# A change to a kernel

A Trainium2 kernel in raw Bass. Each change is traced through the code before it is run; then its result is given, and at the end why.

## The inputs

From the reference program:

~~~python
D_MODEL = 2048
BATCH = 1
SEQ = 256
DEPTH = 2
DEC_BATCH = 8
DEC_SEQ = 8
PAST_LEN = 2048
PAGE_SIZE = 128
N_MIXERS = 2
N_POOL_LAYERS = (DEPTH + 1) // 2
N_MLSTM_LAYERS = DEPTH // 2
POOL_WINDOWS = (2, 4, 8, 16)
N_POOL_GROUPS = len(POOL_WINDOWS)
POOL_GROUP_DIM = D_MODEL // N_POOL_GROUPS
POOL_BUF = max(POOL_WINDOWS) - 1
MLSTM_HEADS = 4
QK_DIM = D_MODEL // 2
V_DIM = D_MODEL
QK_HEAD_DIM = QK_DIM // MLSTM_HEADS
V_HEAD_DIM = V_DIM // MLSTM_HEADS
MLSTM_IN_DIM = 2 * QK_DIM + 2 * V_DIM + 2 * MLSTM_HEADS
CHUNK = 64
GATE_CAP = 15.0
D_FF = 4 * D_MODEL
EPS = 1e-6
kernel_name = "hybrid_pool_mlstm_decoder_step"
_drawn_inputs = setup_inputs
def setup_inputs(seed: int = 0) -> dict:
    key = jax.random.key(seed)
    ks = jax.random.split(key, 20)
    nrm = jax.random.normal
    f32 = jnp.float32
    b_i = 0.1 * nrm(ks[10], (N_MLSTM_LAYERS, MLSTM_HEADS), f32)
    b_f = jnp.linspace(3.0, 6.0, MLSTM_HEADS, dtype=f32)[None, :] + 0.1 * nrm(ks[11], (N_MLSTM_LAYERS, MLSTM_HEADS), f32)
    return {
        "x_prompt": nrm(ks[0], (BATCH, SEQ, D_MODEL), f32),
        "x_sample": nrm(ks[1], (DEC_BATCH, DEC_SEQ, D_MODEL), f32),
        "state_pool": nrm(ks[2], (N_POOL_LAYERS, DEC_BATCH, POOL_BUF, D_MODEL), f32),
        "state_mlstm_C": 0.05 * nrm(ks[3], (N_MLSTM_LAYERS, DEC_BATCH, MLSTM_HEADS, QK_HEAD_DIM, V_HEAD_DIM), f32),
        "state_mlstm_n": 0.1 * nrm(ks[4], (N_MLSTM_LAYERS, DEC_BATCH, MLSTM_HEADS, QK_HEAD_DIM), f32),
        "state_mlstm_m": nrm(ks[5], (N_MLSTM_LAYERS, DEC_BATCH, MLSTM_HEADS), f32),
        "norm_mix": 1.0 + 0.02 * nrm(ks[6], (DEPTH, D_MODEL), f32),
        "norm_ffn": 1.0 + 0.02 * nrm(ks[7], (DEPTH, D_MODEL), f32),
        "norm_final": 1.0 + 0.02 * nrm(ks[8], (D_MODEL,), f32),
        "pool_w": nrm(ks[9], (N_POOL_LAYERS, N_POOL_GROUPS, POOL_GROUP_DIM, POOL_GROUP_DIM), f32) * POOL_GROUP_DIM ** -0.5,
        "pool_scale": 1.0 + 0.02 * nrm(ks[12], (N_POOL_LAYERS, D_MODEL), f32),
        "mlstm_w_in": nrm(ks[13], (N_MLSTM_LAYERS, D_MODEL, MLSTM_IN_DIM), f32) * D_MODEL ** -0.5,
        "mlstm_b_gate": jnp.concatenate([b_i, b_f], axis=-1),
        "mlstm_head_norm": 1.0 + 0.02 * nrm(ks[14], (N_MLSTM_LAYERS, V_DIM), f32),
        "mlstm_w_out": nrm(ks[15], (N_MLSTM_LAYERS, V_DIM, D_MODEL), f32) * V_DIM ** -0.5,
        "ffn_w_up": nrm(ks[16], (DEPTH, D_MODEL, D_FF), f32) * D_MODEL ** -0.5,
        "ffn_w_down": nrm(ks[17], (DEPTH, D_FF, D_MODEL), f32) * D_FF ** -0.5,
    }
def setup_inputs(seed=0):
    import zlib
    import numpy as np
    out = dict(_drawn_inputs(seed))
    spreads = {}
    factors = {}
    for name, (base, spread) in spreads.items():
        noise = np.random.default_rng([zlib.crc32(name.encode()), seed]).standard_normal(out[name].shape)
        drawn = base * np.exp(spread * noise) if base else spread * noise
        out[name] = __import__('jax').numpy.asarray(drawn.astype(out[name].dtype))
    for name, factor in factors.items():
        out[name] = (out[name] * factor).astype(out[name].dtype)
    return out
~~~

## The kernel

This version passes the check below. Parts that the changes do not touch are left out, as marked.

~~~python
from contextlib import ExitStack
import numpy as np
import concourse.bass as bass
from concourse import mybir
F32 = mybir.dt.float32
F32R = mybir.dt.float32r
ACT = mybir.ActivationFunctionType
ALU = mybir.AluOpType
P = 128
D = 2048
KT = D // P
TP, NSEQ, TS = 256, 8, 8
NS = NSEQ * TS
T = TP + NS
TT = 3
ROWS = (P, P, NS)
EPS = 1e-6
RING = 4
# ... lines 19 to 27 left out
NEAR = PAD - TS
B0, B1, BS, BP = 0, P + 16, 2 * P + 16, 2 * P + 16 + NS
B_ALL = BP + NS
HEADS, DK, DV = 4, 256, 512
# ... lines 32 to 34 left out
GP = 32
# ... lines 36 to 39 left out
R_NEGM, R_E, R_WI, R_DEC, R_WK, R_ALL = 0, T, 2 * T, 2 * T + NS, 2 * T + NS + 16, 3 * T + NS + 16
# ... lines 41 to 70 left out
def between(h, c):
    if c == 0:
        return ("num", h, 0)
    if c == 1:
        return ("updp", h, 0)
    pieces = [("turn", h + 1, t) for t in range(TT)] + [None, ("score", h + 1, 0)]
    return pieces[c - 2] if h + 1 < HEADS and c - 2 < len(pieces) else None
def fill_list():
    out = [("cols", 0, 0)] + [("turn", 0, t) for t in range(TT)] + [("score", 0, 0)]
    for h in range(HEADS):
        for b in range(NSEQ):
            out += [between(h, b)] if between(h, b) else []
            out.append(("upd", h, b))
# ... lines 84 to 89 stand in the diff
ITEM = {it: n for n, it in enumerate(ITEMS)}
def c_slot(h, b):
    return (ITEM[h, b] + 3) % C_SLOTS
def c_loads(h, b):
    n = ITEM[h, b]
    return sum(1 for m in range(n % C_SLOTS, n + 1, C_SLOTS) if ITEMS[m][1] != "prompt")
def c_stores(h, b):
    return ITEM[h, b] // C_SLOTS + 1
# ... lines 98 to 100 left out
def bc(ap, shape):
    return ap.unsqueeze(1).broadcast_to(shape)
def build(nc, A, O):
    with ExitStack() as ctx:
# ... lines 105 to 109 left out
        def sem(name):
            return ctx.enter_context(nc.semaphore(name))
# ... lines 112 to 117 left out
        ones = one[:, 0:1].broadcast_to([P, P])
        causal = sb("causal", [P, P])
        causal_s = sb("causal_s", [P, NS])
        seqmask = sb("seqmask", [P, TT, 1 + NSEQ])
# ... lines 122 to 167 left out
        with ExitStack() as r:
            kvp = sb("kvp", [P, 2, DV + DK], F32, r)
            kvs = sb("kvs", [P, DV + DK], F32, r)
            v3 = sb("v3", [P, 2, DV], F32R, r)
            k3 = sb("k3", [P, 2, DK], F32R, r)
# ... lines 173 to 180 left out
            eb = hs[:, 0:448]
# ... lines 182 to 190 left out
            cols = sb("cols", [P, 6, HEADS], F32, r)
            dect = sb("dect", [1 + NSEQ, HEADS], F32, r)
        negm, EW, dec_row = gate_row[:, R_NEGM:R_E], gate_row[:, R_E:R_DEC], gate_row[:, R_DEC:R_WK]
# ... lines 194 to 197 left out
        c_at = [cst[:, 0], cst[:, 1], cst[:, 2], w_raw[:, RING - 1]]
# ... lines 199 to 201 left out
        X = [ctx.enter_context(nc.psum_tensor(f"X{i}", [P, 512], F32)) for i in range(4)]
        x_in = [sem(f"x_in{t}") for t in range(TT)]
# ... lines 204 to 209 left out
        c_in = [sem(f"c_in{i}") for i in range(C_SLOTS)]
        c_out = [sem(f"c_out{i}") for i in range(C_SLOTS)]
# ... lines 212 to 230 left out
        pool_c = sem("pool_chain")
# ... lines 232 to 257 left out
        filled = sem("filled")
        drained = sem("drained")
        drained_a = sem("drained_a")
        eb_exp = sem("eb_exp")
        prep_ok = sem("prep_ok")
# ... lines 263 to 265 left out
        c_hi_ok = sem("c_hi_ok")
        c_lo_ok = sem("c_lo_ok")
# ... lines 268 to 274 stand in the diff
        v3_ok = sem("v3_ok")
        k3_hi_ok = sem("k3_hi_ok")
# ... lines 277 to 279 left out
        x2_turned = sem("x2_turned")
# ... lines 281 to 302 left out
        w_gate = A["mlstm_w_in"][0].rearrange("(k p) n -> p k n", p=P)[:, :, 2 * HEADS * DK + 2 * D:]
# ... lines 304 to 309 left out
        def tok(t):
            return slice(t * P, t * P + ROWS[t])
        def half_of(h):
            return slice(NS * (h % 2), NS * (h % 2) + NS)
        def quarter_of(h, g, n):
            q = (2 * (h % 2) + g + n) % 4
            return slice(q * GP, (q + 1) * GP)
# ... lines 317 to 328 left out
        def scan(eng, link, op):
            for n in range(8):
                w, a, b = 1 << n, scan_p[n % 2], scan_p[1 - n % 2]
                link(eng.tensor_tensor(b[:, P:], a[:, P:], a[:, P - w:P + TP - w], op))
# ... lines 333 to 337 left out
        def _(sp):
            parts = (slice(0, NC), slice(NC, D))
            near = slice(NS, NS + NSEQ * NEAR)
# ... lines 341 to 344 left out
            def gain_load(i, rows, at):
                sp.dma_start(gain[rows, at], A["mix_rows"][rows, at]).then_inc(gain_in[i], 16)
            def residual_load(g):
                sp.dma_start(hT[:, MT * g:MT * g + MT, :], A["x_cols"][:, MT * g:MT * g + MT, :]).then_inc(h_in[g], 16)
            for t in range(TT):
                src = A["x_prompt"][0, t * P:(t + 1) * P, :] if t < 2 else A["x_sample"].rearrange("b t d -> (b t) d")
                sp.dma_start(xrow[0:ROWS[t], t, :], src).then_inc(x_in[t], 16)
            gain_load(0, slice(0, NS), parts[0])
# ... lines 353 to 355 left out
            gain_load(1, slice(0, NS), parts[1])
# ... lines 357 to 364 left out
            gain_load(2, slice(P - GP, P), slice(0, D))
# ... lines 366 to 368 left out
            def state_load(h, b):
                n = ITEM[h, b]
                if n >= C_SLOTS:
                    sp.wait_ge(c_out[c_slot(h, b)], 16 * (c_stores(h, b) - 1))
                elif c_slot(h, b) == C_SLOTS - 1:
                    sp.wait_ge(w_lo_ok, chunk_no(S_QKV + 7, CH - 1) + 1)
# ... lines 375 to 385 stand in the diff
                if h < HEADS:
                    sp.wait_ge(w_lo_ok, chunk_no(S_O, a) - A_RING + 1)
# ... lines 388 to 415 left out
            for h in range(HEADS):
                for c in range(CH):
                    load_o(CH * h + c + A_RING)
                    for it in going:
                        if it + C_SLOTS < len(ITEMS) and ITEMS[it + C_SLOTS][1] != "prompt":
                            state_load(*ITEMS[it + C_SLOTS])
                    going = [ITEM[h, c]]
                    if c == 1:
                        state_store(h, "prompt")
                        going.append(ITEM[h, "prompt"])
                    state_store(h, c)
            for c in range(A_RING, CH):
                if c == RING - 1:
                    sp.wait_ge(c_out[C_SLOTS - 1], 16 * len(ITEMS) // C_SLOTS)
# ... lines 430 to 437 left out
            sp.dma_start(fin_gain, A["norm_final"].rearrange("(o d) -> o d", o=1)[:, D - NC:].broadcast_to([P, NC])).then_inc(fin_in, 16)
            for n, t in enumerate(LAST_TILES):
                rows = tok(t)
                sp.wait_ge(y_done, 2 * n + 1)
                sp.dma_start(O["y_last"][rows, :], yrow[0:ROWS[t], t, D - NC:]).then_inc(y_out, 16)
                sp.wait_ge(y_done, 2 * n + 2)
                sp.dma_start(O["y_first"][:, FT * rows.start:FT * rows.stop], yrow[:, t, 0:FT * ROWS[t]]).then_inc(y_out, 16)
            for i in range(C_SLOTS):
                sp.wait_ge(c_out[i], 16 * len(ITEMS) // C_SLOTS)
# ... lines 447 to 449 left out
            sp.wait_ge(y_out, 16 * 2 * TT)
        @block.gpsimd
        def _(pool):
            n_chain = [0]
            def link(ins):
                n_chain[0] += 1
                ins.then_inc(pool_c, 1)
                pool.wait_ge(pool_c, n_chain[0])
# ... lines 458 to 493 left out
            for at in (0, NS):
                rows = slice(at, at + NS)
# ... lines 496 to 498 left out
            for n in range(4):
                rows = slice(n * GP, (n + 1) * GP)
# ... lines 501 to 515 left out
            def squares(j, base, tiles=KT):
# ... lines 517 to 519 left out
                for k in range(tiles):
# ... lines 521 to 523 left out
                    pool.tensor_tensor(acc[:, :], acc[:, :], sqt[:, :], ALU.add).then_inc(ssq_ok, 1)
                    pool.wait_ge(ssq_ok, KT * j + k + 1)
            link(pool.memset(acc[:, :], 0.0))
            for k in range(KT):
                pool.wait_ge(sq_ok, k + 1)
                pool.tensor_tensor(acc[:, :], acc[:, :], sqt[:, :], ALU.add).then_inc(ssq_ok, 1)
# ... lines 530 to 572 left out
            scan(pool, link, ALU.add)
            link(pool.tensor_copy(nbrow[:, 0:TP], scan_p[0][:, P:]))
            link(pool.tensor_copy(seqs(nbrow), scan_s[1][:, :, 4:]))
            link(pool.tensor_scalar(grow[:, :], grow[:, :], CAP, None, ALU.mult))
            link(pool.tensor_tensor(grow[:, :], grow[:, :], nbrow[:, :], ALU.add))
# ... lines 578 to 580 left out
            link(pool.tensor_copy(scan_p[0][:, P:], grow[:, 0:TP]))
            pool.tensor_copy(scan_s[0][:, :, 4:], seqs(grow)).then_inc(g_ok, 1)
            pool.wait_ge(m_ok, 2)
            m0b = m0[:, :].unsqueeze(2).broadcast_to([HEADS, NSEQ, TS])
            last_s = seqs(mrow)[:, :, TS - 1]
            last_p = mrow[:, TP - 1:TP]
# ... lines 587 to 592 left out
            link(pool.tensor_tensor(gates[:, R_WK:R_WK + TP], grow[:, 0:TP], last_p.broadcast_to([HEADS, TP]), ALU.subtract))
            link(pool.tensor_tensor(seqs(gates, R_WK), seqs(grow),
                                    last_s.unsqueeze(2).broadcast_to([HEADS, NSEQ, TS]), ALU.subtract))
            link(pool.tensor_tensor(mnew[:, 0:1], last_p, nbrow[:, TP - 1:TP], ALU.subtract))
            link(pool.tensor_tensor(mnew[:, 1:], last_s, seqs(nbrow)[:, :, TS - 1], ALU.subtract))
            link(pool.memset(cols[:, :, :], 0.0))
# ... lines 599 to 605 left out
            def rows_of(h):
# ... lines 607 to 609 left out
                pool.dma_start(gate_row[:, :], head_gates[h:h + 1, :].broadcast_to([P, R_WK])).then_inc(rows_in, 16)
            pool.wait_ge(gates_exp, 1)
            pool.dma_start(head_gates, gates[:, 0:R_WK]).then_inc(rows_out, 16)
            pool.wait_ge(rows_out, 16)
            rows_of(0)
# ... lines 615 to 628 stand in the diff
                link(pool.tensor_tensor(s4, att(h), att(h), ALU.mult))
                link(pool.tensor_tensor(s4[:, 0:2], s4[:, 0:2], s4[:, 2:4], ALU.add))
                if h:
                    pool.wait_ge(x3_filled, X3_USES[f"ms{h - 1}"])
                pool.tensor_tensor(hss[:, :], s4[:, 0], s4[:, 1], ALU.add).then_inc(hss_ok, 1)
            def query(h, b):
                n, at = state_no(h, b), slice(b * TS, (b + 1) * TS)
                old = slice((b - 2) % NSEQ * TS, ((b - 2) % NSEQ + 1) * TS)
                pool.wait_ge(q2_ok, 2 * (h + 1))
                if n > 1:
# ... lines 639 to 645 stand in the diff
                    if h and b == 1:
# ... lines 647 to 654 stand in the diff
            pool.dma_start(O["n_sample"][0].rearrange("b h d -> b (h d)"), nrow[1:, :]).then_inc(outs, 16)
            pool.wait_ge(x3_filled, X3_USES["ms3"])
            pool.wait_ge(att_ok, HEADS)
# ... lines 658 to 662 left out
        def _(act):
            shift = [0] * RING
            def split(s, c):
# ... lines 666 to 672 left out
                act.activation(w_hi[:, c % RING], w_raw[:, c % RING], ACT.Copy).then_inc(w_hi_ok, 1)
            def split_o(a):
# ... lines 675 to 678 left out
                act.activation(w_hi[:, o_slot(a)], w_raw[:, o_slot(a)], ACT.Copy).then_inc(w_hi_ok, 1)
            def split_pool(n):
# ... lines 681 to 683 left out
                act.activation(w_hi[:, n % RING], w_raw[:, n % RING], ACT.Copy).then_inc(w_hi_ok, 1)
            def slab(s, after=None, mid=None, last=False):
                for i in range(CH):
# ... lines 687 to 690 left out
                    elif isinstance(s, int) and s == S_OUT and i == 0:
                        split(s, A_LEAD)
                        split(s, LEAD)
                    elif c < CH:
                        split(s, c)
                    elif not last:
# ... lines 697 to 726 left out
            def op_split(j, k, scale):
                act.activation(op_hi[:, k, :], hT[:, k, :], ACT.Copy, scale=scale).then_inc(op_hi_ok, 1)
            def d_hi(g):
                for i in range(MT):
# ... lines 731 to 733 left out
                    act.activation(a_hi[:, k, TP:T], X[i][:, TP:T], ACT.Copy).then_inc(d_hi_ok, 1)
# ... lines 735 to 774 left out
            for j in range(MT):
                s = S_QKV - MT + j
                slab(s, norm_op(s, 1, V_MIX + KT))
                if j == 0:
                    act.wait_ge(small_in, 48)
                    act.wait_ge(gw_lo_ok, 2)
                    for n, at in enumerate((GP, 64)):
                        act.activation(gw_hi[:, :, at:at + HEADS], gw_raw[:, :, n * HEADS:(n + 1) * HEADS],
                                       ACT.Copy).then_inc(gw_hi_ok, 1)
            slab(S_QKV, None, {6: lambda: root(2, Rb[:, :], rv[:, :])})
            act.wait_ge(gz_ok, 3)
            act.activation(grow[:, :], gz[:, 0, :], ACT.Tanh, scale=1.0 / CAP, bias=bgate[:, 0:1]).then_inc(tanh_ok, 1)
            act.activation(gz[:, 1, :], gz[:, 1, :], ACT.Tanh, scale=1.0 / CAP, bias=bgate[:, 1:2]).then_inc(act_c, 1)
            act.wait_ge(act_c, 1)
            act.activation(gz[:, 1, :], gz[:, 1, :], ACT.Exp, scale=-CAP).then_inc(tanh_ok, 1)
            act.wait_ge(tanh_ok, 2)
            act.activation(scan_p[0][:, P:], gz[:, 1, 0:TP], ACT.Ln, bias=1.0).then_inc(tanh_ok, 1)
            act.activation(scan_s[0][:, :, 4:], gz[:, 1, TP:].rearrange("h (b t) -> h b t", t=TS), ACT.Ln,
                           bias=1.0).then_inc(tanh_ok, 1)
# ... lines 794 to 796 left out
            act.activation(gates[:, R_E:], gates[:, R_E:], ACT.Exp).then_inc(gates_exp, 1)
            def prep(h, i):
# ... lines 799 to 813 stand in the diff
                act.wait_ge(r2_inv, h + 1)
# ... lines 815 to 821 stand in the diff
                act.activation(v3[src, g, :], kvs[src, 0:DV], ACT.Copy).then_inc(v3_hi_ok, 1)
                act.activation(v3[quarter_of(h, g, 2), g, :], kvs[src, 0:DV], ACT.Copy).then_inc(v3_hi_ok, 1)
                act.activation(k3[src, g, :], kvs[src, DV:], ACT.Copy).then_inc(k3_hi_ok, 1)
                act.activation(k3[quarter_of(h, g, 1), g, :], kvs[src, DV:], ACT.Copy).then_inc(k3_hi_ok, 1)
            def key(h, b):
                g = b // 4
                if b > 1:
                    act.wait_ge(filled, FILL["upd", h, b - 2])
                elif h:
                    act.wait_ge(filled, FILL["upd", h - 1, NSEQ - 2 + b])
                act.wait_ge(k3_ok, 2 * h + g + 1)
                act.activation(kwb[:, b % 2, :], k3[:, g, :].bitcast(F32), ACT.Copy,
                               scale=parts[:, (2 * h + g) % 4, b % 4:b % 4 + 1]).then_inc(kwb_ok, 1)
            def state_hi(n):
                h, b = n // NSEQ, n % NSEQ
                act.wait_ge(c_in[c_slot(h, b)], 16 * c_loads(h, b))
                if n == 1:
                    act.wait_ge(gemm, used(S_QKV + 7, CH - 1))
                elif n:
                    act.wait_ge(qc_done, n - 1)
                act.activation(c_hi[n % 2], c_at[c_slot(h, b)], ACT.Copy).then_inc(c_hi_ok, 1)
# ... lines 843 to 849 stand in the diff
                z4 = qkv[:, z_block(h):z_block(h) + 4, :]
                act.activation(z4, z4, ACT.Sigmoid).then_inc(ez_ok, 1)
            def att_hi(k):
                act.wait_ge(att_ok, k // 4 + 1)
                act.activation(a_hi[:, k, :], qkv[:, KT + k, :], ACT.Copy).then_inc(att_hi_ok, 1)
# ... lines 855 to 857 left out
            for h in range(HEADS):
                if h:
                    samples_kept(h - 1)
                for c in range(CH):
# ... lines 862 to 864 left out
                    elif h + 1 < HEADS:
# ... lines 866 to 874 left out
                    if c == 1:
                        act.wait_ge(filled, FILL["updp", h, 0])
# ... lines 877 to 882 stand in the diff
                    if state_no(h, c) + 1 < NSEQ * HEADS:
                        state_hi(state_no(h, c) + 1)
# ... lines 885 to 904 left out
            def sample_pairs():
                act.wait_ge(gemm, tile_done(S_END - MT - 1, MT - 1))
                for n, part in enumerate((a_hi, a_lo)):
                    act.activation(s_pair[:, :, n * NS:(n + 1) * NS], part[:, :, TP:T].bitcast(F32), ACT.Copy).then_inc(pair_ok, 1)
# ... lines 909 to 913 left out
            for n, t in enumerate(LAST_TILES):
                rows, r = slice(0, ROWS[t]), rcol[0:ROWS[t], t:t + 1]
                act.wait_ge(last_done, n + 1)
                if t == 2:
                    act.activation(s_half, G[NS:P, t, :], ACT.Copy).then_inc(half_ok, 1)
                    act.wait_ge(both_ok, 1)
                act.activation(relu[rows, 0:2, :].rearrange("p a t -> p (a t)")[:, 0:NC], s_half if t == 2 else G[rows, t, :],
                               ACT.Square, accum_out=scol[rows, t:t + 1]).then_inc(sq_end, 1)
# ... lines 922 to 924 left out
        def _(v):
            n_chain = [0]
            def link(ins):
                n_chain[0] += 1
                ins.then_inc(dve, 1)
                v.wait_ge(dve, n_chain[0])
# ... lines 931 to 961 left out
            def inverse(j, dst, src, n):
                v.tensor_scalar(dst, src, 1.0 / n, EPS, ALU.mult, ALU.add).then_inc(r_inv, 1)
                v.wait_ge(r_inv, 2 * j - 1)
                v.reciprocal(dst, dst).then_inc(r_inv, 1)
            def tile_inverse(t):
                v.wait_ge(x_sq, t + 1)
                r = rcol[0:ROWS[t], t:t + 1]
                v.tensor_scalar(r, xcol[0:ROWS[t], t:t + 1], 1.0 / D, EPS, ALU.mult, ALU.add).then_inc(r0_inv, 1)
# ... lines 970 to 1027 left out
            for g in range(GROUPS):
# ... lines 1029 to 1031 left out
                for m in range(MT):
                    k = MT * g + m
                    v.wait_ge(gemm, pool_tile(g, m))
                    v.scalar_tensor_tensor(out=hT[:, k, :], in0=G[:, m, 0:T], scalar=vec(V_SCALE + k), in1=hT[:, k, :],
                                           op0=ALU.mult, op1=ALU.add).then_inc(evicted, 1)
# ... lines 1037 to 1048 left out
            def add(k0):
                def evict(m):
                    h = hT[:, bass.ds(k0 + m, 1), :]
                    v.tensor_tensor(h, G[:, m:m + 1, 0:T], h, ALU.add).then_inc(evicted, 1)
                return evict
            def add_norm(s, j, col):
                k0 = (s % 4) * MT
                def evict(m):
                    h = hT[:, k0 + m, :]
                    v.tensor_tensor(h, G[:, m, 0:T], h, ALU.add).then_inc(evicted, 1)
# ... lines 1059 to 1063 left out
            def ffn(layer, s0, rj):
# ... lines 1065 to 1073 left out
                with v.Fori(0, MT) as j:
                    slab(s0 + 4 + j, add(j * MT))
                with v.Fori(1, SLICES - 1) as sl:
                    with v.Fori(0, MT) as j:
                        slab(s0 + sl * 8 + j, hidden(s0 + sl * 8 + j, f0 + sl * KT + j * MT))
                    with v.Fori(0, MT) as j:
                        slab(s0 + 4 + sl * 8 + j, add(j * MT))
# ... lines 1081 to 1110 left out
            v.tensor_scalar(mrow[:, 0:TP], scan_p[0][:, P:], 0.0, None, ALU.max).then_inc(m_ok, 1)
            v.tensor_tensor(seqs(mrow), scan_s[1][:, :, 4:], m0[:, :].unsqueeze(2).broadcast_to([HEADS, NSEQ, TS]),
                            ALU.max).then_inc(m_ok, 1)
            with v.Fori(0, 3) as j:
                slab(S_QKV + 4 + j, proj(lambda m: j * MT + (KT + m)))
            def token_gates():
# ... lines 1117 to 1145 stand in the diff
                                           in1=eb[half_of(h), 384:448], op0=ALU.mult, op1=ALU.mult)
                    v.tensor_copy(nts[:, :], X[1][:, 0:18]).then_inc(drained, 1)
                    v.wait_ge(dec_ok, h + 1)
                    for t in range(2):
# ... lines 1150 to 1156 stand in the diff
                                              nts[:, 9 * t + 1:9 * t + 9].unsqueeze(2).broadcast_to([P, NSEQ, TS]), ALU.mult)
                    ins.then_inc(prep_ok, 1)
            slab(S_QKV + 7, proj(lambda m: KT + 12 + m),
                 {0: token_gates, **{i + 1: (lambda i=i: prep(0, i)) for i in range(TT + 2)}})
            def mean_square(h):
                v.wait_ge(x3_filled, X3_USES[f"ms{h}"])
                v.tensor_scalar(r2b[:, :], X[3][:, 0:T], 1.0 / DV, EPS, ALU.mult, ALU.add).then_inc(x3_read, 1)
# ... lines 1164 to 1178 left out
            def samples_out(h):
                v.wait_ge(x2_turned, h + 1)
                v.tensor_tensor(att(h)[:, :, TP:T], X[2][:, 0:4 * NS].rearrange("p (a t) -> p a t", t=NS),
                                bc(rds[:, :], [P, 4, NS]), ALU.mult).then_inc(att_s, 1)
            def state_lo(n):
                h, b = n // NSEQ, n % NSEQ
                v.wait_ge(c_hi_ok, n + 1)
                v.tensor_tensor(c_lo[n % 2], c_at[c_slot(h, b)], c_hi[n % 2].bitcast(F32), ALU.subtract).then_inc(c_lo_ok, 1)
            def group_lo(h, g):
                src = quarter_of(h, g, 0)
                v.wait_ge(v3_hi_ok, 2 * (2 * h + g + 1))
                v.tensor_tensor(v3[quarter_of(h, g, 1), g, :], kvs[src, 0:DV], v3[src, g, :].bitcast(F32),
                                ALU.subtract).then_inc(v3_ok, 1)
                v.wait_ge(k3_hi_ok, 2 * (2 * h + g + 1))
                v.tensor_tensor(k3[quarter_of(h, g, 2), g, :], kvs[src, DV:], k3[src, g, :].bitcast(F32),
# ... lines 1194 to 1201 left out
            def num_out(h):
                v.wait_ge(filled, FILL["num", h, 0])
                for i in range(2):
                    ins = v.tensor_tensor(att(h)[:, 2 * i:2 * i + 2, 0:TP], X[i][:, :].rearrange("p (a t) -> p a t", t=TP),
                                          bc(rd[:, 0:TP], [P, 2, TP]), ALU.mult)
                ins.then_inc(drained, 1)
# ... lines 1208 to 1211 left out
            for h in range(HEADS):
# ... lines 1213 to 1218 left out
                for c in range(CH):
                    if c == 0:
# ... lines 1221 to 1223 left out
                        link(v.tensor_copy(rds[:, :], rd[:, TP:T]))
                        num_out(h)
                    split_o(CH * h + c + A_LEAD)
                    if c == 0:
                        v.wait_ge(x3_filled, X3_USES[f"n{h}"])
# ... lines 1229 to 1241 stand in the diff
                    if c == 6 and h + 1 < HEADS:
                        group_lo(h + 1, 0)
                    if h and c == 3:
# ... lines 1245 to 1258 left out
                    v.wait_ge(filled, FILL["upd", h, c])
                    for t in range(2):
                        st = c_at[c_slot(h, c)][:, t]
                        ins = v.scalar_tensor_tensor(out=st, in0=st, scalar=dec[:, p, 1 + c:2 + c],
                                                     in1=X[t][:, :], op0=ALU.mult, op1=ALU.add)
                    ins.then_inc(drained, 1)
# ... lines 1265 to 1283 left out
            for i in range(C_SLOTS):
                v.wait_ge(c_out[i], 16 * len(ITEMS) // C_SLOTS)
            v.wait_ge(outs, 16 * 4)
            ffn(1, S_FFN1, 3)
            for j in range(MT - 1):
                def evict(m, j=j):
                    k = j * MT + m
                    h = hT[:, k, :]
                    v.tensor_tensor(h, G[:, m, 0:T], h, ALU.add).then_inc(evicted, 1)
# ... lines 1293 to 1302 left out
            for n, t in enumerate(LAST_TILES):
                rows, r = slice(0, ROWS[t]), rcol[0:ROWS[t], t:t + 1]
                v.wait_ge(last_done, n + 1)
                if t == 2:
                    v.wait_ge(half_ok, 1)
                    v.tensor_tensor(s_half, G[0:NS, t, :], s_half, ALU.add).then_inc(both_ok, 1)
# ... lines 1309 to 1313 left out
                v.scalar_tensor_tensor(out=yrow[rows, t, D - NC:], in0=s_half if t == 2 else G[rows, t, :], scalar=r,
                                       in1=fin_gain[rows, :], op0=ALU.mult, op1=ALU.mult).then_inc(y_done, 1)
# ... lines 1316 to 1319 left out
        def _(pe):
            def turn(out, in_, rows=P):
# ... lines 1322 to 1355 left out
            def of_tile(g, i, t):
                f = slice((MT * g + i) * P, (MT * g + i + 1) * P)
                rows, at, b = ((P, slice(0, P + 16), B0), (P, slice(P, TP), B1), (NS + NSEQ * NEAR, slice(TP, T), BS))[t]
# ... lines 1359 to 1366 left out
            def differences(g):
                pe.wait_ge(band_ok, TT * (g + 1))
# ... lines 1369 to 1432 left out
            slab(S_QKV, op_hi, op_lo, None, lambda c: norm_sum(1) if c == 4 else None)
            with pe.Fori(1, 7) as j:
# ... lines 1435 to 1447 stand in the diff
                eye = ident[GP:GP + HEADS, GP:GP + HEADS]
                for t in range(TT):
                    for n, row in enumerate((grow[:, tok(t)], gates[:, R_WK + t * P:R_WK + t * P + ROWS[t]])):
# ... lines 1451 to 1454 left out
                pe.matmul(X[1][0:1 + NSEQ, 0:HEADS], gates[:, R_DEC:R_DEC + 1 + NSEQ], eye,
                          start=True, stop=True).then_inc(filled, 1)
            def prep(h, i):
                q = head_block(h)
                if i < TT:
                    bank_free(("turn", h, i))
                    pe.wait_ge(evicted, tiles_out(S_QKV + (7 if h else 4), MT - 1))
                    rows = slice(0, P) if i < 2 else half_of(h)
                    for n in range(4):
                        turn(X[0][rows, n * P:(n + 1) * P], qkv[:, KT + 4 * h + n, tok(i)])
                    for n in range(2):
                        ins = turn(X[1][rows, n * P:(n + 1) * P], qkv[:, q + 2 + n, tok(i)])
                else:
                    bank_free(("score", h, 0))
                    first = True
                    for rows, a, b, at in ((slice(0, P), 0, TP, 0), (slice(0, P), P, TP, TP), (half_of(h), TP, T, 384)):
                        for t in range(2):
                            pe.matmul(X[0][rows, at:at + b - a], qkv[:, q + 2 + t, a:a + rows.stop - rows.start],
# ... lines 1473 to 1475 left out
                    for t in range(2):
                        ins = pe.matmul(X[1][:, 9 * t:9 * t + 9], nrow[:, h * DK + t * P:h * DK + (t + 1) * P],
                                        ident[0:9, 0:9], start=t == 0, stop=True, skip_group_check=True)
                ins.then_inc(filled, 1)
            slab(S_QKV + 7, op_hi, op_lo, None, lambda c: token_gates() if c == 0 else prep(0, c - 1) if c <= TT + 2 and c != TT + 1 else None)
# ... lines 1481 to 1485 left out
            def samples_turned(h):
# ... lines 1487 to 1490 left out
                ins.then_inc(x2_turned, 1)
            def den(h):
                pe.wait_ge(prep_ok, h + 1)
                if h:
                    pe.wait_ge(x3_read, X3_USES[f"den{h}"] - 1)
                pe.matmul(X[3][:, 0:TP], ones, ST[:, 0:TP], start=True, stop=False, skip_group_check=True)
                pe.matmul(X[3][:, P:TP], ones, ST[:, TP:384], start=False, stop=False, skip_group_check=True)
                pe.matmul(X[3][:, TP:T], one[half_of(h), 0:1].broadcast_to([NS, P]), ST[half_of(h), 384:448], start=False, stop=False,
                          skip_group_check=True)
                for t in range(2):
# ... lines 1501 to 1507 stand in the diff
                    ins = pe.matmul(X[3][0:1 + NSEQ, 0:DK], seqmask[rows, t, :],
                                    kvp[:, t, DV:] if t < 2 else kvs[rows, DV:], start=t == 0, stop=t == TT - 1)
                ins.then_inc(x3_filled, 1)
            def num(h):
                bank_free(("num", h, 0))
                for n in range(4):
                    w = slice(n * P, (n + 1) * P)
                    at = (n % 2) * TP
                    pe.matmul(X[n // 2][:, at:at + TP], kvp[:, 0, w], ST[:, 0:TP], start=n % 2 == 0, stop=False,
                              skip_group_check=True)
                    ins = pe.matmul(X[n // 2][:, at + P:at + TP], kvp[:, 1, w], ST[:, TP:384], start=False, stop=True,
                                    skip_group_check=True)
                ins.then_inc(filled, 1)
            def prompt_state(h):
                bank_free(("updp", h, 0))
                for t in range(2):
                    for i in range(2):
                        ins = pe.matmul(X[t][:, :], kvp[:, i, DV + t * P:DV + (t + 1) * P], kvp[:, i, 0:DV],
                                        start=i == 0, stop=i == 1)
                ins.then_inc(filled, 1)
            def halfway(h, c):
# ... lines 1529 to 1532 left out
                elif c == 1:
                    prompt_state(h)
                elif between(h, c):
                    prep(h + 1, c - 2)
# ... lines 1537 to 1543 stand in the diff
                    s, n = S_O + h, state_no(h, c)
                    pe.wait_ge(w_lo_ok, chunk_no(s, c) + 1)
                    free = (lambda m: pe.wait_ge(evicted, tiles_out(s - 1, m))) if c == 0 else None
                    chunk(o_slot(CH * h + c), op_hi, op_lo, CK * c, c == 0, c == CH - 1, free, None, lambda: halfway(h, c))
# ... lines 1548 to 1553 stand in the diff
                    pe.wait_ge(c_lo_ok, n + 1)
                    pe.wait_ge(qz_ok, 2 * (n + 1))
                    for t in range(2):
                        for i, c2 in enumerate((c_hi[n % 2], c_lo[n % 2])):
# ... lines 1558 to 1560 left out
                    bank_free(("upd", h, c))
                    pe.wait_ge(v3_ok, 2 * h + c // 4 + 1)
                    pe.wait_ge(kwb_ok, n + 1)
# ... lines 1564 to 1571 stand in the diff
            with pe.Fori(1, MT) as j:
                slab(S_OUT + j, a_hi, a_lo)
            ffn(1, S_FFN1, 2)
            def token_sums(x, first, last):
                for t in range(TT):
# ... lines 1577 to 1600 left out
            for c in range(CH - RING):
                pe.wait_ge(w_lo_ok, chunk_no(s, c) + 1)
                for t in range(TT):
# ... lines 1604 to 1609 left out
                if c == 2:
                    for t in range(TT):
# ... lines 1612 to 1647 left out
def kernel(**inputs):
# ... lines 1649 to 1657 left out
    rows = [np.asarray(inputs[name]).reshape(-1, P) for name in ("norm_mix", "norm_ffn", "norm_final", "pool_scale", "mlstm_head_norm")]
# ... lines 1659 to 1670 left out
~~~

## The check

Each version is built for the chip and then run in the instruction-level simulator with its race detector on. The run must end, and the outputs must be finite and agree with the reference within bounds. A version can fail by a data race, a semaphore race, a deadlock, NaN or inf, wrong values, a read of memory that it has not written, or a refusal by the build. The simulator fills memory that was never written with NaN and refuses most reads of bytes that still belong to an earlier tile.

## Change 1, to the kernel above

~~~diff
--- before.py
+++ after.py
@@ -84,6 +84,7 @@
     return out
 FILL = {f: n + 1 for n, f in enumerate(fill_list())}
 ACT_FILL = {f: n + 1 for n, f in enumerate([f for f in fill_list() if f[0] in ("turn", "updp")])}
+DVE_FILL = {f: n + 1 for n, f in enumerate([f for f in fill_list() if f[0] not in ("turn", "updp")])}
 X3_USES = {u: n + 1 for n, u in enumerate(["den0", "n0", "den1", "n1", "ms0", "den2", "n2", "ms1", "den3", "n3", "ms2", "ms3"])}
 ITEMS = [(h, b) for h in range(HEADS) for b in (0, "prompt", *range(1, NSEQ))]
 C_SLOTS = 4
@@ -268,7 +269,6 @@
         q2_ok = sem("q2_ok")
         qz_ok = sem("qz_ok")
         att_s = sem("att_s")
-        kw_ok = sem("kw_ok")
         hss_ok = sem("hss_ok")
         ez_ok = sem("ez_ok")
         v3_hi_ok = sem("v3_hi_ok")
@@ -375,11 +375,10 @@
                 sp.dma_start(c_at[c_slot(h, b)], c_dram[b, h]).then_inc(c_in[c_slot(h, b)], 16)
             def state_store(h, b):
                 if b == "prompt":
-                    sp.wait_ge(drained, FILL["updp", h, 0])
                     sp.wait_ge(drained_a, ACT_FILL["updp", h, 0])
                     sp.dma_start(c_new_p[h], c_at[c_slot(h, b)]).then_inc(c_out[c_slot(h, b)], 16)
                 else:
-                    sp.wait_ge(drained, FILL["upd", h, b])
+                    sp.wait_ge(drained, DVE_FILL["upd", h, b])
                     sp.dma_start(c_new[b, h], c_at[c_slot(h, b)]).then_inc(c_out[c_slot(h, b)], 16)
             def load_o(a):
                 h, c = a // CH, a % CH
@@ -615,14 +614,6 @@
             pool.wait_ge(filled, FILL["cols", 0, 0])
             link(pool.memset(v3[:, :, :].bitcast(F32), 0.0))
             link(pool.memset(k3[:, :, :].bitcast(F32), 0.0))
-            def weigh_keys(h):
-                pool.wait_ge(drained, FILL["turn", h, 2])
-                kp, ks = kvp[:, :, DV:], kvs[half_of(h), DV:]
-                pool.tensor_tensor(kp, kp, cols[:, 1:4:2, h].unsqueeze(2).broadcast_to([P, 2, DK]),
-                                   ALU.mult).then_inc(kw_ok, 1)
-                pool.wait_ge(kw_ok, 2 * h + 1)
-                pool.tensor_scalar(ks, ks, cols[half_of(h), 5, h:h + 1], None, ALU.mult).then_inc(kw_ok, 1)
-                pool.wait_ge(kw_ok, 2 * h + 2)
             def head_squares(h):
                 pool.wait_ge(att_s, h + 1)
                 s4 = qkv[:, sq_block(h):sq_block(h) + 4, :]
@@ -639,7 +630,6 @@
                     pool.wait_ge(qc_done, n - 1)
                 pool.memset(qz[n % 2][:, :, :, old].bitcast(F32), 0.0).then_inc(qz_ok, 1)
                 pool.tensor_copy(qz[n % 2][:, :, :, at], q2[:, :, :, at]).then_inc(qz_ok, 1)
-            weigh_keys(0)
             for h in range(HEADS):
                 for b in range(NSEQ):
                     query(h, b)
@@ -647,8 +637,6 @@
                         head_squares(h - 1)
                     if h + 1 < HEADS and b == 0:
                         rows_of(h + 1)
-                    if h + 1 < HEADS and b == 4:
-                        weigh_keys(h + 1)
             head_squares(HEADS - 1)
             pool.wait_ge(x3_read, X3_USES[f"n{HEADS - 1}"])
             pool.dma_start(O["n_prompt"][0].rearrange("b h d -> b (h d)"), nrow[0:1, :]).then_inc(outs, 16)
@@ -799,15 +787,22 @@
                 p = h % 2
                 if i < TT:
                     act.wait_ge(filled, FILL["turn", h, i])
-                    if i < 2:
-                        act.activation(kvp[:, i, 0:DV], X[0][:, :], ACT.Copy).then_inc(drained_a, 1)
-                    else:
-                        act.activation(kvs[half_of(h), 0:DV], X[0][half_of(h), :], ACT.Copy).then_inc(drained_a, 1)
+                    act.wait_ge(drained, DVE_FILL["cols", 0, 0])
+                    rows = slice(0, P) if i < 2 else half_of(h)
+                    to = kvp[:, i] if i < 2 else kvs[rows]
+                    act.activation(to[:, 0:DV], X[0][rows, :], ACT.Copy)
+                    act.activation(to[:, DV:], X[1][rows, 0:DK], ACT.Copy, scale=cols[rows, 2 * i + 1, h:h + 1]).then_inc(drained_a, 1)
                 elif i == TT:
                     act.wait_ge(rows_in, 16 * (h + 1))
                     act.activation(dec[:, p, :], dec_row, ACT.Copy).then_inc(dec_ok, 1)
+                    if h:
+                        act.wait_ge(prep_ok, h)
+                    if h > 1:
+                        act.wait_ge(x2_turned, h - 1)
+                    act.activation(eb[:, P:TP], negm[:, P:TP], ACT.Exp, bias=cols[:, 0, h:h + 1]).then_inc(eb_exp, 1)
                     act.wait_ge(eb_ok, h + 1)
-                    act.activation(eb[:, 0:384], eb[:, 0:384], ACT.Exp).then_inc(eb_exp, 1)
+                    diagonal = eb[:, 0:384].rearrange("p (a n) -> p a n", n=P)[:, 0:3:2, :]
+                    act.activation(diagonal, diagonal, ACT.Exp).then_inc(eb_exp, 1)
                     act.activation(eb[half_of(h), 384:448], eb[half_of(h), 384:448], ACT.Exp).then_inc(eb_exp, 1)
             slab(S_QKV + 7, None, {i + 1: (lambda i=i: prep(0, i)) for i in range(TT + 1)})
             def root2(h):
@@ -815,7 +810,6 @@
                 act.activation(r2b[:, :], r2b[:, :], ACT.Sqrt).then_inc(r2_ok, 1)
             def group_hi(h, g):
                 act.wait_ge(drained_a, ACT_FILL["turn", h, 2])
-                act.wait_ge(kw_ok, 2 * h + 2)
                 if h:
                     act.wait_ge(filled, FILL["upd", h - 1, 4 * g + 3])
                 src = quarter_of(h, g, 0)
@@ -843,7 +837,7 @@
             def samples_kept(h):
                 act.wait_ge(qc_done, NSEQ * (h + 1))
                 if h + 1 < HEADS:
-                    act.wait_ge(drained, FILL["score", h + 1, 0])
+                    act.wait_ge(drained, DVE_FILL["score", h + 1, 0])
                 act.activation(hs[:, :], X[2][:, :], ACT.Copy).then_inc(hs_kept, 1)
             def gate(h):
                 act.wait_ge(evicted, tiles_out(S_O + h, MT - 1))
@@ -877,6 +871,7 @@
                         n = ITEM[h, "prompt"]
                         if n >= C_SLOTS:
                             act.wait_ge(c_out[c_slot(h, "prompt")], 16 * (c_stores(h, "prompt") - 1))
+                        act.activation(c_at[c_slot(h, "prompt")][:, 0], X[0][:, :], ACT.Copy)
                         act.activation(c_at[c_slot(h, "prompt")][:, 1], X[1][:, :], ACT.Copy).then_inc(drained_a, 1)
                     elif h + 1 < HEADS and 1 < c < TT + 4:
                         prep(h + 1, c - 2)
@@ -1117,29 +1112,22 @@
                 v.wait_ge(filled, FILL["cols", 0, 0])
                 v.tensor_copy(cols[:, :, :], X[0][:, 0:24].rearrange("p (a h) -> p a h", h=HEADS))
                 v.tensor_copy(dect[:, :], X[1][0:1 + NSEQ, 0:HEADS]).then_inc(drained, 1)
-                v.wait_ge(drained, FILL["cols", 0, 0])
+                v.wait_ge(drained, DVE_FILL["cols", 0, 0])
             def prep(h, i):
                 p = h % 2
-                if i < TT:
-                    v.wait_ge(filled, FILL["turn", h, i])
-                    if i < 2:
-                        v.tensor_copy(kvp[:, i, DV:], X[1][:, 0:DK]).then_inc(drained, 1)
-                    else:
-                        v.tensor_copy(kvs[half_of(h), DV:], X[1][half_of(h), 0:DK]).then_inc(drained, 1)
-                elif i == TT:
+                if i == TT:
                     v.wait_ge(rows_in, 16 * (h + 1))
                     if h:
                         v.wait_ge(prep_ok, h)
                     v.scalar_tensor_tensor(out=eb[:, 0:P], in0=negm[:, 0:P], scalar=cols[:, 0, h:h + 1], in1=causal[:, :],
                                            op0=ALU.add, op1=ALU.add)
-                    v.tensor_scalar(eb[:, P:TP], negm[:, P:TP], cols[:, 0, h:h + 1], None, ALU.add)
                     v.scalar_tensor_tensor(out=eb[:, TP:384], in0=negm[:, P:TP], scalar=cols[:, 2, h:h + 1],
                                            in1=causal[:, :], op0=ALU.add, op1=ALU.add)
                     v.scalar_tensor_tensor(out=eb[half_of(h), 384:448], in0=negm[half_of(h), TP:T], scalar=cols[half_of(h), 4, h:h + 1],
                                            in1=causal_s[half_of(h), :], op0=ALU.add, op1=ALU.add).then_inc(eb_ok, 1)
-                else:
+                elif i == TT + 1:
                     v.wait_ge(filled, FILL["score", h, 0])
-                    v.wait_ge(eb_exp, 2 * h + 2)
+                    v.wait_ge(eb_exp, 3 * h + 3)
                     v.scalar_tensor_tensor(out=ST[:, 0:384], in0=X[0][:, 0:384], scalar=QSCALE, in1=eb[:, 0:384],
                                            op0=ALU.mult, op1=ALU.mult)
                     v.scalar_tensor_tensor(out=ST[half_of(h), 384:448], in0=X[0][half_of(h), 384:448], scalar=QSCALE,
@@ -1150,7 +1138,7 @@
                         ins = v.scalar_tensor_tensor(out=qw[:, t, :], in0=qkv[:, head_block(h) + t, TP:T], scalar=QSCALE,
                                                      in1=EW[:, T:T + NS], op0=ALU.mult, op1=ALU.mult)
                     link(ins)
-                    v.wait_ge(drained, FILL["score", h, 0])
+                    v.wait_ge(drained, DVE_FILL["score", h, 0])
                     for t in range(2):
                         ins = v.tensor_tensor(qn[:, t, :].rearrange("p (b t) -> p b t", t=TS),
                                               qw[:, t, :].rearrange("p (b t) -> p b t", t=TS),
@@ -1229,13 +1217,7 @@
                         nh = nrow[:, h * DK:(h + 1) * DK]
                         v.scalar_tensor_tensor(out=nh, in0=nh, scalar=dect[:, h:h + 1], in1=X[3][0:1 + NSEQ, 0:DK],
                                                op0=ALU.mult, op1=ALU.add).then_inc(x3_read, 1)
-                    if c == 1:
-                        v.wait_ge(filled, FILL["updp", h, 0])
-                        n = ITEM[h, "prompt"]
-                        if n >= C_SLOTS:
-                            v.wait_ge(c_out[c_slot(h, "prompt")], 16 * (c_stores(h, "prompt") - 1))
-                        v.tensor_copy(c_at[c_slot(h, "prompt")][:, 0], X[0][:, :]).then_inc(drained, 1)
-                    elif h + 1 < HEADS and 1 < c < TT + 4:
+                    if h + 1 < HEADS and 1 < c < TT + 4:
                         prep(h + 1, c - 2)
                     if c == 2:
                         group_lo(h, 1)
@@ -1435,13 +1417,12 @@
                 slab(S_QKV + j, op_hi, op_lo)
             order = fill_list()
             def bank_free(f):
-                n = order.index(f)
-                if n:
-                    pe.wait_ge(drained, n)
-                    for e in reversed(order[:n]):
-                        if e in ACT_FILL:
-                            pe.wait_ge(drained_a, ACT_FILL[e])
-                            break
+                done = order[:order.index(f)]
+                by_dve, by_act = ([e for e in done if e in by] for by in (DVE_FILL, ACT_FILL))
+                if by_dve:
+                    pe.wait_ge(drained, DVE_FILL[by_dve[-1]])
+                if by_act:
+                    pe.wait_ge(drained_a, ACT_FILL[by_act[-1]])
             def token_gates():
                 pe.wait_ge(gates_exp, 1)
                 pe.wait_ge(gz_ok, 3)
@@ -1501,7 +1482,7 @@
                     ins = pe.matmul(X[3][:, TP:T], ones, qn[:, t, :], start=False, stop=t == 1, skip_group_check=True)
                 ins.then_inc(x3_filled, 1)
             def keys_sum(h):
-                pe.wait_ge(kw_ok, 2 * h + 2)
+                pe.wait_ge(drained_a, ACT_FILL["turn", h, 2])
                 pe.wait_ge(x3_read, X3_USES[f"n{h}"] - 1)
                 for t in range(TT):
                     rows = slice(0, P) if t < 2 else half_of(h)
@@ -1537,7 +1518,6 @@
                 elif c == CH - 1 and h + 1 < HEADS:
                     den(h + 1)
             den(0)
-            keys_sum(0)
             for h in range(HEADS):
                 p = h % 2
                 for c in range(CH):
@@ -1548,6 +1528,7 @@
                     if h and c == 2:
                         head_norm_sum(h - 1)
                     if c == 0:
+                        keys_sum(h)
                         if h:
                             pe.wait_ge(att_s, h)
                         pe.matmul(X[2][:, :], ST[half_of(h), 384:512], kvs[half_of(h), 0:DV], start=True, stop=False)
@@ -1564,8 +1545,6 @@
                     for t in range(2):
                         ins = pe.matmul(X[t][:, :], kwb[:, c % 2, t * P:(t + 1) * P], v3[:, c // 4, :], start=True, stop=True)
                     ins.then_inc(filled, 1)
-                if h + 1 < HEADS:
-                    keys_sum(h + 1)
             samples_turned(HEADS - 1)
             slab(S_OUT, a_hi, a_lo, lambda k: pe.wait_ge(att_lo_ok, k + 1),
                  lambda c: head_norm_sum(HEADS - 1) if c == 2 else None)
~~~

### Trace

1. Hunks in order.
 - `DVE_FILL` is added: the rank of each fill that DVE drains.
 - Semaphore `kw_ok` is removed.
 - `state_store` waits only on `drained_a` for the prompt, and on `DVE_FILL` for updates.
 - Pool: `weigh_keys` and its calls go (`kvp`, `kvs`, `cols`, `kw_ok`).
 - ACT `prep`: both turn banks X[0] and X[1] are evicted, keys scaled by `cols`. The middle third of `eb` is made by one Exp with bias. `eb_exp` now rises three times per head.
 - ACT `group_hi` loses its `kw_ok` wait.
 - `samples_kept` is renumbered.
 - ACT evicts both halves of the prompt state.
 - DVE: `token_gates` is renumbered, turn evictions go, the `eb[:, P:TP]` write goes, the `eb_exp` wait becomes `3 * h + 3`, and the prompt eviction goes.
 - PE: `bank_free` is rewritten. `keys_sum` waits on `drained_a` and moves into `c == 0`.

2. Do the two counters match their lists? `fill_list` gives cols, turn 0 to 2, score, num, upd(0,0), updp, upd(0,1), and so on. DVE increments `drained` at cols (1), score 0 (2), num 0 (3), upd(0,0) (4) and upd(0,1) (5). Then come upd(0,2) to upd(0,5) (6 to 9), score 1 (10), upd(0,6) (11) and upd(0,7) (12). At c=6, `prep(1, 4)` runs before the upd eviction, and the list also puts score 1 before upd(0,6). ACT increments `drained_a` at the three turns (1 to 3), updp 0 (4) and turn 1 (5 to 7). The last head has num, updp and eight upds only. The numbers agree.

3. Can PE refill a bank still being read? `bank_free(("turn",0,0))` waits `drained` 1. For ("score",0,0) it waits `drained` 1 and `drained_a` 3. For ("updp",0,0) it waits `drained` 4 and `drained_a` 3. For ("upd",0,1) it waits 4 and 4. In each pair of ACT evictions the increment sits on the second, and the Trainium skill gives ScalarE a strict FIFO queue. FIFO alone is not a statement about completion, but the X[0] copy precedes the X[1] copy in that one stream, and no other engine reads those banks in between. Nothing here points to a conflict.

4. Are `cols` ready for ACT? `act.wait_ge(drained, DVE_FILL["cols", 0, 0])` waits for 1, which DVE raises after copying `cols` and `dect`. The scale index `2 * i + 1` gives 1, 3, 5, the same columns `weigh_keys` used (`1:4:2` and 5), on `half_of(h)` rows for i=2. Scale is a [P, 1] operand with start partitions 0 or 64. Legal and written.

5. The three parts of `eb`. DVE writes columns 0:128, 256:384 and the half-rows 384:448, then raises `eb_ok`. ACT writes 128:256 itself; its `diagonal` view picks blocks 0 and 2 of three. The regions are disjoint, and DVE reads the whole after `eb_exp` reaches 3, 6, 9, 12, equal to three increments per head. `eb` lies over `hs`. For head 2, ACT waits `x2_turned` 1, so PE has finished with the `hs` that `samples_kept(0)` wrote. For head 1 no earlier `hs` exists. The earlier head's `eb` read is covered by `prep_ok` h. `negm` is loaded before the Exp by the `rows_in` wait. This closes.

6. Prompt slot. ITEM(0,"prompt") is 1, slot 0; ITEM(1,"prompt") is 10, slot 1. ACT waits `c_out` before writing both halves when n is at least 4, and the store waits `drained_a`. The half DVE used to write is now ordered by ACT's own wait.

7. Does moving `keys_sum` deadlock? X[3] use order: den0, n0 in head 0 at c=0, den1 at c=7, n1 in head 1 at c=0, ms0 at c=2. It equals `X3_USES`. DVE at c=0 drains num, runs `split_o`, then waits for n{h}. PE fills num in `halfway` inside the chunk, before `keys_sum`. `keys_sum` needs `drained_a` for turn h, already reached, and `x3_read` for den. No cycle appears in the printed lines.

8. The removed `kw_ok` waits. On PE, the replacement is `drained_a`, since ACT now writes `kvp` and `kvs` keys. On ACT, `group_hi` reads `kvs`, written by ACT and covered by `drained_a`. But what else did `kw_ok` order? Pool's stream is:
 - `pool.wait_ge(filled, FILL["cols", 0, 0])`
 - `link(pool.memset(v3[:, :, :].bitcast(F32), 0.0))`
 - `link(pool.memset(k3[:, :, :].bitcast(F32), 0.0))`
 - formerly `weigh_keys(0)`, which raised `kw_ok` to 2.
 ACT's `act.wait_ge(kw_ok, 2 * h + 2)` for h=0 therefore also placed ACT's first writes of `v3` and `k3` after these memsets.

9. Is that order still supplied? `group_hi(0, 0)` now waits only on `drained_a` 3, ACT's own count; the `if h:` wait is skipped. It then writes `v3[src, 0, :]`, `v3[quarter_of(0,0,2), 0, :]`, and two quarters of `k3`, all bytes that the memsets cover.
 Which increments follow the memsets on Pool? `link` raises `pool_c`, which the printed lines show only Pool waiting for. The next is `qz_ok` in `query(0, 0)`, which PE awaits at head 0, c=0. `rows_in` 16 comes from a DMA issued before the memsets, so ACT's wait for it in `prep(0, TT)` orders nothing here. `filled` cols precedes the memsets. `eb_ok`, `eb_exp` and `prep_ok` for head 0 depend on DVE and PE work before any `qz_ok` wait.

10. Could the PE path close it? PE's order at c=0 is the chunk, `keys_sum`, the `qz_ok` wait, state matmuls, then `pe.wait_ge(v3_ok, 1)`. `v3_ok` 1 requires DVE `group_lo(0, 0)`, which requires `v3_hi_ok` 2 from `group_hi(0, 0)`. So this group must run before upd(0,0) is filled, and the only PE signal after `qz_ok` and before it is `qc_done` 1. In the printed code ACT first awaits that in `state_hi(2)`, issued at c=1. `state_hi(1)` waits on `gemm` of S_QKV+7, which precedes `qz_ok`. The call of `group_hi(0, 0)` is in left-out lines, but the data dependency puts it ahead of upd(0,0), and the function itself prints no other wait.
 Group 1 of head 0 may run later, after `qc_done` 1; head 1 onward is ordered by `filled` of upd. The DVE writes of `v3` and `k3` inherit the hole, since they follow only ACT's `v3_hi_ok` and `k3_hi_ok`.

11. Weighing. The counters, the banks, `eb` and the moved `keys_sum` hold. The removed `kw_ok` carried a second duty: it ordered Pool's zeroing of `v3` and `k3` before ACT's first high-part writes. No printed line replaces it. In time the memsets probably finish early, so the values would likely stay right, but two engines write the same SBUF bytes with nothing between them, which the race detector should report. The forecast is a data race on `v3`, then `k3`, at head 0, group 0.

Verdict before the run: it fails with a data race (chance of passing: 8 in 100).

### Result

The version failed with a data race.

~~~text
RaceCondition: Single-core race (core 0)
WRITE(v3) without proper synchronization with prior op WRITE(v3) which is Pool instruction #342, but this WRITE is only synchronized with Pool instructions through #337.
Prior Instruction I-1406 :  PL Memset wait:S[filled]>=1 out=[dt.float32@v3_set:[[1024, 128], [1, 1024]]] mode=Const constant=0  update:S[pool_chain]++1
Current Instruction I-2828 : ACT Activation wait:S[drained_a]>=3 out=[dt.float32r@v3_set:[[1024, 32], [1, 512]]] in=[dt.float32@kvs_set:[[768, 32], [1, 512]], 0, 1, 0] func=ActivationFunctionType.Copy  update:S[v3_hi_ok]++1
~~~

## Trying a fix

Step 9 found it: I-1406, Pool #342, is the `v3` memset; I-2828, ACT in `group_hi(0, 0)`, waits only `drained_a` 3, reaching Pool through #337. The completion of both memsets must reach ACT; waiting inside `group_hi` covers `k3` and the DVE low parts too.

~~~diff
--- before.py
+++ after.py
@@ -270,4 +270,5 @@
         qz_ok = sem("qz_ok")
         att_s = sem("att_s")
+        zeroed = sem("zeroed")
         hss_ok = sem("hss_ok")
         ez_ok = sem("ez_ok")
@@ -613,6 +614,7 @@
             rows_of(0)
             pool.wait_ge(filled, FILL["cols", 0, 0])
-            link(pool.memset(v3[:, :, :].bitcast(F32), 0.0))
-            link(pool.memset(k3[:, :, :].bitcast(F32), 0.0))
+            pool.memset(v3[:, :, :].bitcast(F32), 0.0).then_inc(zeroed, 1)
+            pool.memset(k3[:, :, :].bitcast(F32), 0.0).then_inc(zeroed, 1)
+            pool.wait_ge(zeroed, 2)
             def head_squares(h):
                 pool.wait_ge(att_s, h + 1)
@@ -810,4 +812,5 @@
                 act.activation(r2b[:, :], r2b[:, :], ACT.Sqrt).then_inc(r2_ok, 1)
             def group_hi(h, g):
+                act.wait_ge(zeroed, 2)
                 act.wait_ge(drained_a, ACT_FILL["turn", h, 2])
                 if h:
~~~

ACT now waits for both memsets before any write of `v3` or `k3`, and DVE inherits that through `v3_hi_ok` and `k3_hi_ok`. The memsets need only `filled` 1, so no cycle forms. `zeroed` ends at 2 and takes the place of the removed `kw_ok`. The remaining risk is a second race that this one hid, likely at ACT's new early write of `eb[:, P:TP]` or at a left-out wait. The printed orders hold, so a pass is likely. Chance of passing: 80 in 100.

The patched version passed the check.

The run confirms that ordering `group_hi` after both memsets removes the race and that no second fault shows; the patched version was not run on a chip. It cures the fault and keeps the change whole. "The memsets need only `filled` 1" is false: Pool first waits for `rows_out` 16 too, which closes no cycle. Pool's own `pool.wait_ge(zeroed, 2)` is not needed for the cure; no run tested it alone.

## Why change 1 failed

A wait orders only what the increments it counts follow. Before the change, `link` made Pool wait for both memsets before `weigh_keys(0)` raised `kw_ok` to 2, and ACT waited for that count. ACT's own `drained_a` cannot replace it.

On a chip the engines synchronize only through semaphores, as the Trainium skill's overview states, so a late memset could zero parts already written. Whether the timing ever allows it was not run.

The trace in hindsight. The forecast was right. Step 8 decided it, by asking what else `kw_ok` ordered; step 9 found no substitute.

Step 2's counts hold on recount: score 1 is `drained` 10, the last upd of head 0 is 12, and turn 1 is `drained_a` 5 to 7.

Step 10 placed `group_hi(0, 0)` by data dependency because its call is left out, and said so. Step 7's absence of a cycle rested on printed lines only; the patched version, which keeps the moved `keys_sum`, bears it out in the simulator.

To carry over. When a change removes a semaphore with the work that raised it, list every earlier access that the old wait also ordered, such as a buffer's first memset, on the raising engine or on an engine it had waited for. For each one that touches the same bytes as the later work, find what still orders the two.
